# A change to a kernel

A Trainium2 kernel in Tile for eight cores. Each change is traced through the code before it is run; then its result is given, and at the end why.

## The inputs

From the reference program:

~~~python
D_MODEL = 1024
BATCH = 1
SEQ = 512
DEPTH = 2
N_A = DEPTH // 2
N_B = DEPTH - N_A
PLE_DIM = 256
SSM_WIDTH = D_MODEL
SSM_GROUP = 16
SSM_GROUPS = SSM_WIDTH // SSM_GROUP
SSM_STATE = 64
SSM_CHUNK = 128
DT_MIN = 0.001
DT_MAX = 0.1
HEAD_DIM = 64
V_DIM = 2 * HEAD_DIM
N_HEADS = D_MODEL // V_DIM
ATTN_WIDTH = N_HEADS * V_DIM
Q_BLOCK = 128
REL_BUCKETS = 32
REL_MAX_EXACT = REL_BUCKETS // 2
REL_MAX_DIST = 128
EPS = 1e-6
NEG_INF = -1e30
kernel_name = "yoco_s5_diffattn_hybrid"
_drawn_inputs = setup_float32
def setup_float32(seed: int = 0) -> dict:
    key = jax.random.key(0)
    ks = iter(jax.random.split(key, 40))
    def nrm(shape, std):
        return jax.random.normal(next(ks), shape, jnp.float32) * std
    def gain(shape):
        return 1.0 + nrm(shape, 0.02)
    E, G, P, C = SSM_WIDTH, SSM_GROUPS, SSM_STATE, SSM_GROUP
    inp = {}
    inp['x'] = nrm((BATCH, SEQ, D_MODEL), 1.0)
    inp['p'] = nrm((DEPTH, BATCH, SEQ, PLE_DIM), 1.0)
    inp['a_norm_g'] = gain((N_A, D_MODEL))
    inp['a_w_in'] = nrm((N_A, D_MODEL, 2 * E), D_MODEL ** -0.5)
    inp['a_lam_re'] = -0.5 + nrm((N_A, G, P), 0.01)
    inp['a_lam_im'] = jnp.float32(math.pi) * jnp.arange(P, dtype=jnp.float32) + nrm((N_A, G, P), 0.01)
    inp['a_log_dt'] = jax.random.uniform(next(ks), (N_A, G), jnp.float32, math.log(DT_MIN), math.log(DT_MAX))
    inp['a_b_re'] = nrm((N_A, G, P, C), (2 * C) ** -0.5)
    inp['a_b_im'] = nrm((N_A, G, P, C), (2 * C) ** -0.5)
    inp['a_c_re'] = nrm((N_A, G, C, P), 0.5)
    inp['a_c_im'] = nrm((N_A, G, C, P), 0.5)
    inp['a_d'] = nrm((N_A, E), 1.0)
    inp['a_w_glu'] = nrm((N_A, E, 2 * E), E ** -0.5)
    inp['a_w_out'] = nrm((N_A, E, D_MODEL), E ** -0.5)
    inp['kv_norm_g'] = gain((D_MODEL,))
    inp['w_k'] = nrm((D_MODEL, N_HEADS * 2 * HEAD_DIM), D_MODEL ** -0.5)
    inp['w_v'] = nrm((D_MODEL, N_HEADS * V_DIM), D_MODEL ** -0.5)
    inp['k_norm_g'] = gain((HEAD_DIM,))
    inp['b_norm_g'] = gain((N_B, D_MODEL))
    inp['b_w_in'] = nrm((N_B, D_MODEL, N_HEADS * 2 * HEAD_DIM + ATTN_WIDTH), D_MODEL ** -0.5)
    inp['b_q_norm_g'] = gain((N_B, HEAD_DIM))
    inp['b_lam_q1'] = nrm((N_B, HEAD_DIM), 0.1)
    inp['b_lam_k1'] = nrm((N_B, HEAD_DIM), 0.1)
    inp['b_lam_q2'] = nrm((N_B, HEAD_DIM), 0.1)
    inp['b_lam_k2'] = nrm((N_B, HEAD_DIM), 0.1)
    inp['b_subln_g'] = gain((N_B, V_DIM))
    inp['b_w_out'] = nrm((N_B, ATTN_WIDTH, D_MODEL), ATTN_WIDTH ** -0.5)
    inp['rel_bias'] = nrm((REL_BUCKETS, N_HEADS), 0.5)
    inp['ple_w_proj'] = nrm((DEPTH, PLE_DIM, D_MODEL), 0.5 * PLE_DIM ** -0.5)
    inp['ple_w_gate'] = nrm((DEPTH, D_MODEL, D_MODEL), D_MODEL ** -0.5)
    return inp
def setup_float32(seed=0):
    import zlib
    import numpy as np
    out = dict(_drawn_inputs(seed))
    spreads = {}
    factors = {'a_norm_g': 7.872,
     'a_lam_re': 8.0,
     'kv_norm_g': 5.733,
     'k_norm_g': 8.0,
     'b_norm_g': 5.893,
     'b_q_norm_g': 8.0,
     'b_lam_q1': 5.462,
     'b_lam_k1': 8.0,
     'b_subln_g': 8.0}
    for name, (base, spread) in spreads.items():
        noise = np.random.default_rng([zlib.crc32(name.encode()), seed]).standard_normal(out[name].shape)
        drawn = base * np.exp(spread * noise) if base else spread * noise
        out[name] = __import__('jax').numpy.asarray(drawn.astype(out[name].dtype))
    for name, factor in factors.items():
        out[name] = (out[name] * factor).astype(out[name].dtype)
    return out
def setup_inputs():
    return {k: jnp.asarray(v).astype(jnp.bfloat16) for k, v in setup_float32(0).items()}
~~~

## The kernel

This version passes the check below. Parts that the changes do not touch are left out, as marked.

~~~python
import math
import ml_dtypes
import numpy as np
import concourse.bass as bass
import concourse.tile as tile
from concourse import mybir
from concourse.replica_groups import PhysicalAddress, get_dma_mask_from_physical, logical_to_physical_core_id
F32 = mybir.dt.float32
F16 = mybir.dt.float16
BF = mybir.dt.bfloat16
A = mybir.AluOpType
AF = mybir.ActivationFunctionType
AX = mybir.AxisListType
GROUPS = [list(range(8))]
EPS = 1e-6
LAM_INIT = 0.8 - 0.6 * math.exp(-0.3)
TWO_PI = 6.283185
def input_shard_spec():
    s = ("core_a", "core_b", "hbm")
    return {
        "x": (None, s, None),
        "p": (None, None, s, None),
# ... lines 23 to 34 left out
def _bucket(rel):
    n = max(rel, 0)
    if n < 16:
        return n
    nf = np.float32(n)
    v = np.log(nf / np.float32(16)) / np.float32(math.log(128 / 16)) * np.float32(16)
    return min(16 + int(np.float32(v)), 31)
# ... lines 42 to 57 left out
def kernel(tc, ins, outs):
    nc = tc.nc
    out = outs[0]
    V, S, G, PE, SP = nc.vector, nc.scalar, nc.gpsimd, nc.tensor, nc.sync
# ... lines 62 to 67 left out
    with ExitStack() as es:
# ... lines 69 to 72 left out
        dr = es.enter_context(tc.tile_pool(name="dr", bufs=1, space=bass.MemoryType.DRAM))
        es.enter_context(nc.allow_non_contiguous_dma(reason="small parameter layouts"))
        es.enter_context(nc.allow_low_precision(reason="fp16 activations"))
        def bank(name, shape=None, dt=F32):
            return ps.tile(shape or [128, 512], dt, name=name, tag="b")
        ET = mybir.EngineType
# ... lines 79 to 82 left out
        AG = dict(repeat="R p f -> S p R f")
        A2A = dict(rearrange="R p S f -> S p R f")
        def open_(dsts, stream):
            cm = tc.collective(replica_groups=GROUPS, shared_outs=dsts, sems=len(dsts), stream=stream)
            return cm, cm.__enter__(), dsts
        def push(opened, first, srcs, **kw):
            cm, cc, dsts = opened
            these = list(zip(dsts[first:], srcs, cc.sems[first:]))
            incs = [cc.remote_dma_broadcast_einops(d, s_, remote_sem=rs, **kw) for d, s_, rs in these]
            for (d, _, rs), inc in zip(these, incs):
                cc.wait_inc(rs, inc, acquire=[d])
        def send_(opened, srcs, between=None, **kw):
            cm, cc, dsts = opened
            incs = []
            for d, s_, rs in zip(dsts, srcs, cc.sems):
                if incs and between:
                    between()
                incs.append(cc.remote_dma_broadcast_einops(d, s_, remote_sem=rs, **kw))
            for d, rs, inc in zip(dsts, cc.sems, incs):
                cc.wait_inc(rs, inc, acquire=[d])
            cm.__exit__(None, None, None)
        xt0 = sb.tile([128, 2, 8, 4, 64], F16, name="xt0")
        yallt = sb.tile([128, 2, 8, 256], F16, name="yallt")
        yall = [yallt[:, h] for h in range(2)]
        y2a = sb.tile([128, 8, 64], F16, name="y2a")
        xallt = sb.tile([128, 4, 8, 2, 64], F16, name="xallt")
        xall = [xallt[:, i] for i in range(4)]
        stall = sb.tile([128, 8, 2, 64], F16, name="stall")
        o2a = sb.tile([128, 8, 64], F16, name="o2a")
        V1 = sb.tile([16, 128], BF, name="V1")
        ldt = sb.tile([4, 2], BF, name="ldt")
        cst = sb.tile([128, 73], F32, name="cst")
        bt = sb.tile([128, 2, 4, 16], BF, name="bt")
        ct_n = sb.tile([128, 2, 64], BF, name="ct_n")
        xo = sb.tile([64, 1024], BF, name="xo")
        idb = sb.tile([128, 128], BF, name="idb")
        SP.dma_start(out=xo[:], in_=ins["x"][0])
        S.dma_start(out=idb[:], in_=id_d[:, :])
        SP.dma_start(out=V1[0:4, :], in_=ins["a_lam_re"][0].rearrange("(q g) p -> q (g p)", g=2))
        SP.dma_start(out=V1[4:8, :], in_=ins["a_lam_im"][0].rearrange("(q g) p -> q (g p)", g=2))
        S.dma_start(out=V1[8:16, :], in_=ins["a_norm_g"][0].rearrange("(k p) -> k p", p=128))
        G.dma_start(out=ldt[:], in_=ins["a_log_dt"][0, :].rearrange("(q g) -> q g", g=2))
        G.dma_start(out=cst[:], in_=cst_d[:, :])
        c0 = open_([xt0[:, h].rearrange("p r k t -> p r (k t)") for h in range(2)], "c0")
        pid = SP.partition_id()
        wuz = sb.tile([128, 8, 2, 128], BF, name="wuz", tag="wa")
# ... lines 129 to 135 left out
        wproj = sb.tile([128, 2, 2, 1024], BF, name="wproj")
        V2 = sb.tile([20, 128], BF, name="V2")
        rb = sb.tile([33, 1], BF, name="rb")
        lv = sb.tile([1, 4, 64], BF, name="lv")
# ... lines 140 to 148 left out
        dum = sb.tile([128, 1], F32, name="dum")
        V.memset(dum[:], 1.0)
        dum2 = sb.tile([128, 1], F32, name="dum2")
        def preload(f):
            S.activation(dum2[:], dum[:], f)
        preload(AF.Exp)
        W = sb.tile([128, 2, 9, 2, 16, 4], F16, name="W")
        KB = sb.tile([128, 8, 128], F16, name="KB")
        XW = sb.tile([128, 2, 8, 4, 2, 16], F16, name="XW")
        id16 = sb.tile([128, 128], F16, name="id16")
        ones = sb.tile([128, 128], BF, name="ones")
        bones = sb.tile([128, 128], BF, name="bones")
        k64 = sb.tile([1, 128], BF, name="k64")
# ... lines 162 to 164 left out
        wm = sb.tile([128, 512], BF, name="wm")
# ... lines 166 to 168 left out
        mgc = sb.tile([128, 2], F32, name="mgc")
# ... lines 170 to 173 left out
        S4 = [psS.tile([128, 512], F32, name=f"S4{i}", tag=f"S4{i}") for i in range(4)]
        wbank = [S4[0][:]]
        def warm(n):
            for _ in range(n):
                PE.matmul(wbank[0], lhsT=ones[:], rhs=wm[:], start=True, stop=True)
        ncst = cst[:, 0:9]
        mcst = cst[:, 9:73]
        ssx = sb.tile([64, 1], F32, name="ssx")
        rsx = sb.tile([64, 1], F32, name="rsx")
        junk = rot.tile([128, 1024], BF, name="junk", tag="big")
        xn = sb.tile([64, 1024], F16, name="xn")
        ldw = sb.tile([4, 2, 64], BF, name="ldw")
        V.tensor_copy(ldw[:], ldt[:].unsqueeze(2).to_broadcast([4, 2, 64]))
        V.scalar_tensor_tensor(junk[0:64, :], xo[:], 1.0, xo[:], A.mult, A.mult, accum_out=ssx[:])
        vps = bank("vps", [128, 20], BF)
        warm(3)
        PE.transpose(vps[:, 0:16], V1[:], idb[0:16, 0:16])
        PE.transpose(vps[:, 16:20], ldw[:].rearrange("q g p -> q (g p)"), idb[0:4, 0:4])
        warm(6)
        pv = sb.tile([128, 20], F32, name="pv")
        V.tensor_copy(pv[:], vps[:])
        V.tensor_copy(id16[:], idb[:])
        lr, li, g_a, ld = pv[:, 0:4], pv[:, 4:8], pv[:, 8:16], pv[:, 16:20]
        dt_ = sb.tile([128, 4], F32, name="dt_")
        S.activation(dt_[:], ld, AF.Exp)
        aa = sb.tile([128, 4], F32, name="aa")
        th = sb.tile([128, 4], F32, name="th")
        na = sb.tile([128, 9, 4], F32, name="na")
        mg = sb.tile([128, 9, 4], F32, name="mg")
        MAGIC = 12582912.0
        angS = sb.tile([128, 2, 36], F32, name="angS")
        rndS = sb.tile([128, 2, 36], F32, name="rndS")
# ... lines 206 to 208 left out
        hvx = sb.tile([64, 1], F32, name="hvx")
        ntx = sb.tile([64, 1], F32, name="ntx")
# ... lines 211 to 225 left out
        scS = sb.tile([128, 2, 36], F32, name="scS")
        S.activation(scS[:], angS[:], AF.Sin, scale=TWO_PI)
        t8 = sb.tile([128, 4], F32, name="t8")
        t8r = sb.tile([128, 4], F32, name="t8r")
# ... lines 230 to 232 left out
        ang = sb.tile([128, 2, 256], F32, name="ang")
        rnd = sb.tile([128, 2, 256], F32, name="rnd")
# ... lines 235 to 241 left out
        fm = sb.tile([128, 8, 4], F32, name="fm")
# ... lines 243 to 249 left out
        pw = sb.tile([128, 2, 36], F32, name="pw")
# ... lines 251 to 255 left out
        pws = sb.tile([128, 3, 9, 4], F16, name="pws")
        xh0 = [sb.tile([128, 4, 64], F16, name=f"xh0{h}") for h in range(2)]
        xtp = [bank(f"xtp{h}", [128, 4, 64], F16) for h in range(2)]
        for k in range(8):
            PE.transpose(xtp[k // 4][:, k % 4], xn[:, k * 128 : (k + 1) * 128], id16[0:64, 0:64])
        warm(3)
        V.tensor_tensor(
            xh0[0][:], xtp[0][:], g_a[:, 0:4].unsqueeze(2).to_broadcast([128, 4, 64]), A.mult
# ... lines 264 to 278 left out
        R = sb.tile([128, 4, 2, 64], F32, name="R")
        def rot_setup():
            G.tensor_copy(
                R[:].rearrange("p q r k -> p q (r k)"),
                mg[:, 8].unsqueeze(2).to_broadcast([128, 4, 128]),
            )
            G.memset(R[:, :, :, 0:1], 0.0)
            G.tensor_tensor(ang[:, 0], ang[:, 0], rnd[:, 0], A.subtract)
        send_(c0, [xh0[h][:].rearrange("p k t -> p (k t)") for h in range(2)], between=rot_setup, **AG)
        c1 = open_(yall, "c1")
        wg = sb.tile([128, 8, 2, 128], BF, name="wg")
        pt = sb.tile([64, 2, 256], BF, name="pt")
        wout = sb.tile([128, 8, 1024], BF, name="wout", tag="wo")
        wgate = sb.tile([128, 8, 1024], BF, name="wgate", tag="wgt")
        wkv = sb.tile([128, 8, 2, 128], BF, name="wkv")
        wqz = sb.tile([128, 8, 2, 128], BF, name="wqz")
        oh = sb.tile([33, 640], BF, name="oh")
        sel = sb.tile([16, 512], BF, name="sel")
        S.copy(pt[0:1, 0, 0:1], xh0[1][0:1, 3, 63:64])
        SP.dma_start(out=pt[:], in_=ins["p"][:, 0].rearrange("l t d -> t l d"))
        wglu = ins["a_w_glu"][0].rearrange("(k p) n -> p k n", p=128)
# ... lines 300 to 309 left out
        sc = sb.tile([128, 3, 4, 64], F16, name="sc")
# ... lines 311 to 315 left out
        CP = sb.tile([128, 2, 16, 4], BF, name="CP")
        for g2 in range(2):
            pr = slice(64 * g2, 64 * g2 + 64)
            S.copy(
                CP[pr].rearrange("p r c q -> p r q c"),
                ctp[pr].rearrange("p r (q g c) -> p r q g c", q=4, g=2)[:, :, :, g2],
# ... lines 322 to 326 left out
        gg = sb.tile([128, 7, 8, 4], F32, name="gg")
# ... lines 328 to 335 left out
        TX = sb.tile([128, 4, 8, 4, 16], F16, name="TX")
        def cprod(eng, dst, coef, mat, n):
            eng.tensor_tensor(
                dst,
                coef.unsqueeze(3).to_broadcast([128, n, 4, 16]),
                mat.unsqueeze(1).to_broadcast([128, n, 4, 16]),
                A.mult,
            )
        def cadd(eng, dst, T, r):
            for g2 in range(2):
                pr = slice(64 * g2, 64 * g2 + 64)
                eng.tensor_tensor(
                    dst[pr, r, :, :, g2].rearrange("p n q c -> p (n q) c"),
                    T[pr, 2 * r].rearrange("p n q c -> p (n q) c"),
                    T[pr, 2 * r + 1].rearrange("p n q c -> p (n q) c"),
                    A.add,
                )
        XS = sb.tile([128, 2, 8, 128], F16, name="XS")
        def xs_transpose(xp, r, n0, n1):
            for n in range(n0, n1):
                PE.transpose(xp[:, n - n0], XW[:, r, n].rearrange("p q g c -> p (q g c)"), id16[:])
        def wprod(eng, dst, coef, mat):
            eng.tensor_tensor(
                dst,
                coef.unsqueeze(2).to_broadcast([128, 9, 16, 4]),
                mat.unsqueeze(1).to_broadcast([128, 9, 16, 4]),
                A.mult,
            )
        def wadd(eng, r):
            for g2 in range(2):
                pr = slice(64 * g2, 64 * g2 + 64)
                eng.tensor_tensor(
                    W[pr, r, :, g2].rearrange("p n c q -> p n (c q)"),
                    TW[pr, 2 * r].rearrange("p n c q -> p n (c q)"),
                    TW[pr, 2 * r + 1].rearrange("p n c q -> p n (c q)"),
                    A.add,
                )
        TW = sb.tile([128, 4, 9, 16, 4], F16, name="TW", tag="wb")
# ... lines 374 to 382 left out
        wprod(V, TW[:, 2], pws[:, 2], CP[:, 1])
        warm(4)
        pu = bank("pu")
        def pu_half(h):
            for k in range(4 * h, 4 * h + 4):
                PE.matmul(pu[:], lhsT=wuz[:, k, 0], rhs=xt0[:, k // 4, :, k % 4], start=k == 0, stop=k == 7)
        u = sb.tile([128, 8, 64], F16, name="u")
        pu_half(0)
        xp0 = bank("xp0", [128, 8, 128], F16)
        xs_transpose(xp0, 0, 0, 8)
        S.copy(XS[:, 0], xp0[:])
        pu_half(1)
        V.tensor_copy(u[:], pu[:].rearrange("p (k j) -> p j k", j=8))
        xp1 = [bank(f"xp1{h}", [128, 4, 128], F16) for h in range(2)]
        for h in range(2):
            xs_transpose(xp1[h], 1, 4 * h, 4 * h + 4)
        S.copy(XS[:, 1, 0:4], xp1[0][:])
        V.tensor_copy(XS[:, 1, 4:8], xp1[1][:])
        wprod(V, TW[:, 3], pws[:, 1], CP[:, 0])
# ... lines 402 to 413 left out
        Sv = sb.tile([128, 4, 2, 64], F16, name="Sv")
        for q in range(4):
            S.copy(Sv[:, q].rearrange("p r k -> p (r k)"), S4[q][:, 0:128])
        preload(AF.Gelu_apprx_tanh)
        P1 = sb.tile([128, 4, 2, 64], F16, name="P1")
        P2 = sb.tile([128, 4, 2, 64], F16, name="P2")
        gt = sb.tile([128, 4, 2, 64], F16, name="gt")
        H = sb.tile([128, 4, 2, 64], F16, name="H")
        Q1 = sb.tile([128, 4, 2, 64], F16, name="Q1")
        Q2 = sb.tile([128, 4, 2, 64], F16, name="Q2")
        def hv(t_, h):
            return t_[:, 2 * h : 2 * h + 2]
        def fl(t_, h):
            return hv(t_, h).rearrange("p q r k -> p (q r k)")
        def rotate(d1, d2, src, h):
            sch = sc[:, :, 2 * h : 2 * h + 2]
            V.tensor_tensor(hv(d2, h)[:, :, 0], hv(src, h)[:, :, 1], sch[:, 0], A.mult)
            V.tensor_tensor(hv(d2, h)[:, :, 1], hv(src, h)[:, :, 0], sch[:, 2], A.mult)
            V.tensor_tensor(
                hv(d1, h), hv(src, h), sch[:, 1].unsqueeze(2).to_broadcast([128, 2, 2, 64]), A.mult
            )
# ... lines 435 to 446 left out
        pv2 = sb.tile([128, 20], F32, name="pv2")
        S.copy(pv2[:], vp2[:])
        g_kv, g_b = pv2[:, 0:8], pv2[:, 8:16]
        g_sub, g_q, g_k, dcol = (pv2[:, 16 + i : 17 + i] for i in range(4))
        pz = bank("pz")
        def pz_part(k0, k1):
            for k in range(k0, k1):
                PE.matmul(pz[:], lhsT=wuz[:, k, 1], rhs=xt0[:, k // 4, :, k % 4], start=k == 0, stop=k == 7)
# ... lines 455 to 466 left out
        for q in range(4):
            rows = slice(32 * q, 32 * q + 32)
            S.copy(KB[rows, :, 32 * q : 32 * q + 32], kp[rows])
        did = sb.tile([128, 128], F16, name="did")
        G.tensor_scalar(did[:], id16[:], dcol, None, A.mult)
        G.tensor_tensor(KB[:, 0], KB[:, 0], did[:], A.add)
        tz = sb.tile([128, 512], F32, name="tz", tag="f2a")
# ... lines 474 to 492 left out
        y = [sb.tile([128, 256], F16, name=f"y{h}") for h in range(2)]
# ... lines 494 to 499 left out
        zz = sb.tile([128, 512], F32, name="zz", tag="f2b")
        V.scalar_tensor_tensor(zz[:], tz[:], 1.0, pz[:], A.add, A.mult)
        def transpose_own(dst, src, n, ident, dt, scale=1.0):
            tp = bank("tpo", [128, n, 64], dt)
            for k in range(n):
                PE.transpose(tp[:, k], src[:, k * 128 : (k + 1) * 128], ident[0:64, 0:64])
            S.mul(dst, tp[:], scale)
        xoT = sb.tile([128, 8, 64], BF, name="xoT")
        transpose_own(xoT[:], xo[:], 8, idb, BF)
        pTt = []
        for l in range(2):
            pT = sb.tile([128, 2, 64], BF, name=f"pT{l}")
            transpose_own(pT[:], pt[:, l], 2, idb, BF, scale=1.0 - 0.5 * l)
            pTt.append(pT)
        pp = sb.tile([128, 8, 64], F16, name="pp")
        ppt = [sb.tile([128, 512], F16, name=f"ppt{l}") for l in range(2)]
        def ple_proj(l):
            pps = bank("pps", [128, 8, 64])
            for c in range(8):
                for k in range(2):
                    PE.matmul(
                        pps[:, c],
                        lhsT=wproj[:, l, k, c * 128 : (c + 1) * 128],
                        rhs=pTt[l][:, k],
                        start=k == 0,
                        stop=k == 1,
                    )
            S.mul(pp[:], pps[:], 0.5)
        def ple_tok(l, o_):
            for k in range(2):
                for a in range(2):
                    PE.matmul(
                        o_[64 * a : 64 * a + 64, :], lhsT=pTt[l][:, k],
                        rhs=wproj[:, l, k, 512 * a : 512 * a + 512], start=k == 0, stop=k == 1,
                    )
            S.mul(ppt[l][:], o_, 0.5 + 0.5 * l)
        warm(3)
        line = sb.tile([128, 640], BF, name="line")
        for h in range(2):
            lp = bank("lp", [128, 320])
            PE.matmul(
                lp[:], lhsT=rb[:].to_broadcast([33, 128]), rhs=oh[:, 320 * h : 320 * h + 320],
                start=True, stop=True,
            )
            S.copy(line[:, 320 * h : 320 * h + 320], lp[:])
        S.copy(wproj[0:1, 0, 0, 0:1], line[0:1, 639:640])
        SP.dma_start(out=wproj[:, 0], in_=ins["ple_w_proj"][0].rearrange("(k p) n -> p k n", p=128))
        SP.dma_start(out=wgate[:, 0:3], in_=wgt_r[:, 0:3])
        scr = dr.tile([128 * 640], BF, name="scr")
        TB = sb.tile([128, 512], BF, name="TB")
        skew = scr[127 : 127 + 128 * 639].rearrange("(p f) -> p f", f=639)[:, 0:512]
        lp2 = sb.tile([1, 2, 64], F32, name="lp2")
        V.tensor_tensor(lp2[:], lv[:, 0::2], lv[:, 1::2], A.mult)
        lse = sb.tile([1, 2], F32, name="lse")
        V.reduce_sum(lse[:], lp2[:], axis=AX.X)
        gsub = sb.tile([128, 1], F32, name="gsub")
        V.tensor_scalar(gsub[:], g_sub, 0.5 * (1.0 - LAM_INIT), None, A.mult)
        gq8 = sb.tile([128, 1], F32, name="gq8")
        V.tensor_scalar(gq8[:], g_q, 0.125, None, A.mult)
        y2 = sb.tile([128, 8, 64], F16, name="y2")
        y2f = y2[:].rearrange("p s f -> p (s f)")
        for h in range(2):
            pgb = bank("pgb", [128, 256])
            pga = bank("pga", [128, 256])
            for k in range(8):
                PE.matmul(pgb[:], lhsT=wg[:, k, 1], rhs=yall[h][:, k], start=k == 0, stop=k == 7)
            for k in range(8):
                PE.matmul(pga[:], lhsT=wg[:, k, 0], rhs=yall[h][:, k], start=k == 0, stop=k == 7)
            tb = rot.tile([128, 256], F32, name="tb")
            S.activation(tb[:], pgb[:], AF.Tanh, scale=0.5)
            ts_ = slice(256 * h, 256 * h + 256)
            V.scalar_tensor_tensor(tb[:], tb[:], 1.0, zz[:, ts_], A.add, A.mult)
            V.scalar_tensor_tensor(y2f[:, ts_], tb[:], 0.25, pga[:], A.mult, A.mult)
        ple_proj(0)
        ple_tok(0, bank("ppk")[:])
        warm(2)
        send_(c2, [y2[:]], **A2A)
        c3 = open_(
            [xall[i].rearrange("p r k t -> p r (k t)") for i in range(4)] + [stall[:].rearrange("p r s t -> p r (s t)")],
            "c3",
        )
        V.tensor_copy(wgate[0:1, 3, 0:1], y2[0:1, 7, 63:64])
        SP.dma_start(out=wgate[:, 3:4], in_=wgt_r[:, 3:4])
        SP.dma_start(out=wgate[:, 4:8], in_=wgt_r[:, 4:8])
        SP.dma_start(out=scr[:].rearrange("(p f) -> p f", f=640), in_=line[:])
        SP.dma_start(out=wkv[:, :, 0, :], in_=ins["w_k"].rearrange("(k p) n -> p k n", p=128))
        bwin = ins["b_w_in"][0].rearrange("(k p) n -> p k n", p=128)
        SP.dma_start(out=wqz[:, :, 0], in_=bwin[:, :, bass.ds(pid * 128, 128)])
        wkvf = sb.tile([128, 8, 2, 128], F16, name="wkvf")
        wqzf = sb.tile([128, 8, 2, 128], F16, name="wqzf", tag="wb")
        def square64(sq, xs, h):
            S.activation(sq[:, 4 * h : 4 * h + 4], xs, AF.Square)
        def sumsq64(sp_, sq, h):
            for c in range(4 * h, 4 * h + 4):
                PE.matmul(sp_[:], lhsT=ones[:], rhs=sq[:, c], start=c == 0, stop=c == 7)
        def meansq64(sp_, name):
            ms = sb.tile([128, 64], F32, name=name + "ms")
            V.tensor_scalar(ms[:], sp_[:], 1.0 / 1024, EPS, A.mult, A.add)
            return ms
        def mm64(o_, w, act, c0, c1):
            for c in range(c0, c1):
                for k in range(8):
                    PE.matmul(
                        o_[:, c - c0],
                        lhsT=w[:, k, c * 128 : (c + 1) * 128],
                        rhs=act[:, k],
                        start=False,
                        stop=k == 7,
                        skip_group_check=True,
                    )
        def layer_tail(res, wo, act, wgt, name, middle):
            x1 = sb.tile([128, 8, 64], F16, name=name + "x1", tag="tx1")
            sq = sb.tile([128, 8, 64], BF, name=name + "sq1", tag="tsq")
            nss = bank(name + "ss", [128, 1])
            for h in range(2):
                cs = slice(4 * h, 4 * h + 4)
                po = bank(name + "po", [128, 4, 64])
                res(po, h)
                mm64(po, wo, act, 4 * h, 4 * h + 4)
                square64(sq, po[:], h)
                V.tensor_copy(x1[:, cs], po[:])
            def sums(h):
                for c in range(4 * h, 4 * h + 4):
                    for a in range(2):
                        PE.matmul(
                            nss[64 * a : 64 * a + 64], lhsT=sq[:, c], rhs=ones[:, 0:1], start=c == 0, stop=c == 7
                        )
            sums(0)
            pg = [bank(name + f"pg{i}", [128, 256]) for i in range(2)]
            def gate(k0, k1, i):
                for k in range(k0, k1):
                    for a in range(2):
                        PE.matmul(
                            pg[i][64 * a : 64 * a + 64], lhsT=x1[:, k],
                            rhs=wgt[:, k, 512 * a + 256 * i : 512 * a + 256 * i + 256],
                            start=k == 0, stop=k == 7,
                        )
            gate(0, 4, 0)
            sums(1)
            middle(x1)
            gate(0, 4, 1)
            gate(4, 8, 0)
            gate(4, 8, 1)
            ms, hv_, rs, nt_ = (sb.tile([128, 1], F32, name=name + nm) for nm in ("ms", "hv", "rs", "nt"))
            V.tensor_scalar(ms[:], nss[:], 4.0 / 1024, 4.0 * EPS, A.mult, A.add)
            V.tensor_scalar(rs[:].bitcast(I32), ms[:].bitcast(I32), -0.5, 1597463007.0, A.mult, A.add)
            V.tensor_scalar(hv_[:], ms[:], -0.5, None, A.mult)
            for _ in range(2):
                V.scalar_tensor_tensor(nt_[:], rs[:], rs[:], hv_[:], A.mult, A.mult)
                V.scalar_tensor_tensor(rs[:], nt_[:], 1.5, rs[:], A.add, A.mult)
            ths = [rot.tile([128, 256], F16, name=name + "th", tag="tth") for _ in range(2)]
            for i in range(2):
                S.activation(ths[i][:], pg[i][:], AF.Tanh, scale=rs[:])
            return ths
        def gated(l, th, i):
            V.tensor_tensor(th[:], th[:], ppt[l][:, 256 * i : 256 * i + 256], A.mult)
        x2a = sb.tile([128, 2, 2, 2, 64], F16, name="x2a")
        x2t = [x2a[:, i].rearrange("p c a t -> p (c a) t") for i in range(2)]
        kt = lambda k: 4 * (k % 2) + k // 2
        xp = sb.tile([128, 8, 64], F16, name="xp", tag="txp")
        def res_a(po, h):
            PE.matmul(
                po[:].rearrange("p c t -> p (c t)"), lhsT=idb[:],
                rhs=xoT[:, 4 * h : 4 * h + 4].rearrange("p c t -> p (c t)"), start=True, stop=False, skip_group_check=True,
            )
        def res_b(po, h):
            for i in range(2):
                PE.matmul(
                    po[:, 2 * i : 2 * i + 2], lhsT=id16[:], rhs=x2a[:, i, :, h], start=i == 0, stop=False,
                    skip_group_check=True,
                )
        ths = layer_tail(
            res_a, wout, y2a, wgate, "A",
            lambda x1: G.tensor_tensor(xp[:], x1[:], pp[:], A.add),
        )
        warm(1)
        for i in range(2):
            gated(0, ths[i], i)
        for i in range(2):
            tx = bank("tx", [128, 2, 2, 64])
            for c in range(2):
                PE.matmul(
                    tx[:, c].rearrange("p a t -> p (a t)"), lhsT=ths[i][:, 128 * c : 128 * c + 128], rhs=id16[:],
                    start=c == 0, stop=c == 1, skip_group_check=True,
                )
            for c in range(2):
                V.tensor_tensor(x2a[:, i, c], tx[:, c], xp[:, 2 * i + c :: 4], A.add)
        push(c3, 0, [x2a[:, i // 2, i % 2].rearrange("p a t -> p (a t)") for i in range(4)], **AG)
        def fold(eng, dst, src, g, i, h):
            kv = lambda t: t.rearrange("p (a h c) i n -> p h a c i n", a=2, h=2)[:, h, :, :, i]
            eng.tensor_tensor(
                kv(dst[:]), kv(src[:]),
                g.rearrange("p (a h c) -> p h a c", a=2, h=2)[:, h].unsqueeze(3).to_broadcast([128, 2, 2, 128]),
                A.mult,
            )
        sq2 = sb.tile([128, 8, 64], BF, name="sq2", tag="tsq")
        n2ss = bank("n2ss", [128, 64])
        for h in range(2):
            square64(sq2, x2t[h], h)
            sumsq64(n2ss, sq2, h)
        preload(AF.Sqrt)
        warm(3)
        fold(V, wkvf, wkv, g_kv, 0, 0)
        ms2 = meansq64(n2ss, "n2")
        iv2 = sb.tile([128, 64], F32, name="iv2")
        st = sb.tile([128, 2, 64], F16, name="st")
        V.reciprocal(iv2[:], ms2[:])
        V.tensor_scalar(st[:, 1].bitcast(BF), ms2[:], EPS, None, A.mult)
        S.activation(st[:, 0], iv2[:], AF.Sqrt)
        S.copy(wkv[0:1, 0, 1, 0:1], st[0:1, 0, 0:1])
        SP.dma_start(out=wkv[:, :, 1, :], in_=ins["w_v"].rearrange("(k p) n -> p k n", p=128))
        SP.dma_start(out=TB[:], in_=skew)
        SP.dma_start(out=wqz[:, :, 1], in_=bwin[:, :, bass.ds(pid * 128 + 1024, 128)])
        push(c3, 4, [st[:].rearrange("p s t -> p (s t)")], **AG)
        c3[0].__exit__(None, None, None)
        for k in (2, 3, 6, 7):
            G.tensor_scalar(wqzf[:, k, 0], wqz[:, k, 0], g_b[:, k : k + 1], None, A.mult)
        c4 = open_([o2a[:]], "c4")
        r2all = stall[:, :, 0]
        e2row = stall[0:1, :, 1].bitcast(BF)
        fold(V, wqzf, wqz, g_b, 0, 0)
        fold(V, wkvf, wkv, g_kv, 0, 1)
        e2c = sb.tile([1, 512], BF, name="e2c")
        V.tensor_copy(e2c[:].rearrange("o (r t) -> o r t", r=8), e2row)
        fold(V, wkvf, wkv, g_kv, 1, 0)
        fold(V, wkvf, wkv, g_kv, 1, 1)
        wout2 = sb.tile([128, 8, 1024], BF, name="wout2", tag="wo")
        wgate2 = sb.tile([128, 8, 1024], BF, name="wgate2", tag="wgt")
        SP.dma_start(out=wout2[:], in_=ins["b_w_out"][0].rearrange("(k p) n -> p k n", p=128))
        SP.dma_start(out=wproj[:, 1], in_=ins["ple_w_proj"][1].rearrange("(k p) n -> p k n", p=128))
        SP.dma_start(out=wgate2[:], in_=ins["ple_w_gate"][1].rearrange("(k p) n -> p k n", p=128))
        o2 = sb.tile([128, 8, 64], F16, name="o2")
        o2f = o2[:].rearrange("p s f -> p (s f)")
        stt, scr_ps = {}, {}
        lo, hi, al = slice(0, 256), slice(256, 512), slice(0, 512)
        pk, pq = bank("pk"), bank("pq")
        sqs = [sb.tile([128, 512], BF, name=nm + "sq") for nm in "kq"]
        raw = [sb.tile([128, 512], F32, name=nm + "raw", tag=t) for nm, t in (("k", "f2a"), ("q", "f2b"))]
        for h in range(4):
            for i, (o_, w) in enumerate(((pk, wkvf), (pq, wqzf))):
                for k in range(2):
                    PE.matmul(
                        o_[:], lhsT=w[:, kt(2 * h + k), 0], rhs=xall[h][:, :, k],
                        start=h + k == 0, stop=h == 3 and k == 1,
                    )
                if h == 3:
                    S.activation(sqs[i][:], o_[:], AF.Square)
        def proj(o_, w, k0, k1):
            for k in range(k0, k1):
                PE.matmul(o_[:], lhsT=w[:, kt(k), 1], rhs=xall[k // 2][:, :, k % 2], start=k == 0, stop=k == 7)
        kqss = bank("kqss", [128, 16])
        for t in range(4):
            PE.matmul(
                kqss[:, 4 * t : 4 * t + 4], lhsT=e2c[:, 128 * t : 128 * t + 128], rhs=k64[:, 0:4], start=t == 0,
                stop=False, skip_group_check=True,
            )
        def kq_sums(i):
            for t in range(4):
                PE.matmul(
                    kqss[:, 4 * t + 2 * i : 4 * t + 2 * i + 2], lhsT=sqs[i][:, 128 * t : 128 * t + 128],
                    rhs=bones[:, 0:128:64], start=False, stop=True, skip_group_check=True,
                )
        ivn = [sb.tile([128, 8], F32, name=f"ivn{i}") for i in range(2)]
        rn = [sb.tile([128, 8], F32, name=f"rn{i}") for i in range(2)]
        rhl = [sb.tile([128, 2, 8], BF, name=f"rhl{i}") for i in range(2)]
        rTs = [sb.tile([16, 128], BF, name=f"rTs{i}") for i in range(2)]
        kT = sb.tile([128, 512], F16, name="kT")
        qT = sb.tile([128, 512], F16, name="qT")
        pvt = bank("pvt")
        rT = bank("rT", [16, 2, 128], BF)
        vT = sb.tile([128, 8, 64], F16, name="vT")
        def rnorm(i):
            V.reciprocal(
                ivn[i][:].rearrange("p (t c) -> p t c", t=4),
                kqss[:].rearrange("p (t i c) -> p t i c", t=4, i=2)[:, :, i],
            )
            S.activation(rhl[i][:, 0], ivn[i][:], AF.Sqrt, scale=64.0)
            S.activation(rn[i][:], ivn[i][:], AF.Sqrt, scale=64.0)
            V.tensor_tensor(rhl[i][:, 1], rn[i][:], rhl[i][:, 0], A.subtract)
        def rspread(i):
            PE.transpose(rT[:, i], rhl[i][:].rearrange("p h n -> p (h n)"), idb[:])
            V.tensor_copy(rTs[i][:], rT[:, i])
        def rrows(i):
            for t in range(4):
                PE.matmul(
                    S4[2 + i][:, 128 * t : 128 * t + 128],
                    lhsT=sel[:, 128 * t : 128 * t + 128], rhs=rTs[i][:], start=True, stop=True,
                )
        def score_bias(St, b):
            for c in range(2):
                PE.matmul(
                    St[c], lhsT=idb[:], rhs=TB[:, 384 - 128 * b : 512], start=True, stop=False, skip_group_check=True
                )
        St3 = [S4[c][:] for c in range(2)]
        St2 = [S4[2 + c][:, 0:384] for c in range(2)]
        kq_sums(0)
        rnorm(0)
        proj(pvt, wkvf, 0, 2)
        S.mul(raw[0][:], pk[:], g_k)
        kq_sums(1)
        rnorm(1)
        S.mul(raw[1][:], pq[:], gq8[:])
        S.activation(lse[:], lse[:], AF.Exp)
        score_bias(St3, 3)
        rspread(0)
        proj(pvt, wkvf, 2, 4)
        rspread(1)
        rrows(0)
        proj(pvt, wkvf, 4, 5)
        rrows(1)
        proj(pvt, wkvf, 5, 8)
        V.tensor_tensor(kT[:], raw[0][:], S4[2][:], A.mult)
        for hs in (hi, lo):
            V.tensor_tensor(qT[:, hs], raw[1][:, hs], S4[3][:, hs], A.mult)
        V.tensor_tensor(vT[:], pvt[:].rearrange("p (r t) -> p r t", r=8), r2all, A.mult)
        for k in range(8):
            S.mul(wqzf[:, k, 1], wqz[:, k, 1], g_b[:, k : k + 1])
        nl1 = sb.tile([1, 1], F32, name="nl1")
        nl2 = sb.tile([1, 2], BF, name="nl2")
        nlam = sb.tile([128, 1], F32, name="nlam")
        G.tensor_tensor(nl1[:], lse[:, 1:2], lse[:, 0:1], A.subtract)
        G.tensor_scalar(nl1[:], nl1[:], -LAM_INIT, None, A.add)
        G.tensor_copy(nl2[:, 0:1], nl1[:])
        G.tensor_tensor(nl2[:, 1:2], nl1[:], nl2[:, 0:1], A.subtract)
        def scores(St, b):
            n = 128 * (b + 1)
            qs = slice(128 * b, 128 * b + 128)
            for c in range(2):
                d_ = slice(64 * c, 64 * c + 64)
                PE.matmul(St[c], lhsT=qT[d_, qs], rhs=kT[d_, 0:n], start=False, stop=True, skip_group_check=True)
            scr_ps[b] = St
        scores(St3, 3)
        score_bias(St2, 2)
        scores(St2, 2)
        pvb = bank("pvb")
        pv_ = pvb[:].bitcast(F16)[:, 0:512].rearrange("p (t d) -> p t d", t=4)
        vv = sb.tile([128, 4, 128], F16, name="vv")
        for t in range(4):
            PE.transpose(pv_[:, t], vT[:, 2 * t : 2 * t + 2].rearrange("p r t -> p (r t)"), id16[:])
        S.copy(vv[:], pv_)
        z_ = sb.tile([128, 8, 64], F32, name="z_")
        zf = z_[:].rearrange("p r t -> p (r t)")
        e_ = sb.tile([128, 512], F32, name="e_", tag="f2c")
        zz2 = sb.tile([128, 512], F32, name="zz2")
        SM = sb.tile([128, 4, 2], F32, name="SM")
        RR = sb.tile([128, 4, 2], F32, name="RR")
        rat = sb.tile([128, 4], F32, name="rat")
        SSO = sb.tile([128, 6, 4], F32, name="SSO")
        def exps(b):
            n = 128 * (b + 1)
            nm, St = stt[b], scr_ps[b]
            E = sb.tile([128, 2, n], F16, name=f"E{b}")
            for c in range(2):
                S.activation(
                    E[:, c], St[c], AF.Exp, bias=nm[:, c : c + 1], accum_out=SM[:, b, c : c + 1]
                )
            stt[b] = E
        def probs(b):
            n = 128 * (b + 1)
            E = stt[b]
            P = rot.tile([128, 512], BF, name="P")
            V.scalar_tensor_tensor(P[:, 0:n], E[:, 1], rat[:, b : b + 1], E[:, 0], A.mult, A.add)
            tp = S4[0 if b % 2 else 2][:].bitcast(BF)[:, 0:512].rearrange("p (k q) -> p k q", k=4)
            for kb in range(b + 1):
                PE.transpose(tp[:, kb], P[:, kb * 128 : kb * 128 + 128], idb[:])
            stt[b] = tp
        def pv_copy(b, copy):
            tp = stt[b]
            PT = rot.tile([128, 4, 128], BF, name="PT")
            copy(PT[:, 0 : b + 1], tp[:, 0 : b + 1])
            for kb in range(b + 1):
                PE.matmul(op[b], lhsT=PT[:, kb], rhs=vv[:, kb], start=kb == 0, stop=kb == b)
        def squares(b):
            sq = rot.tile([128, 128], BF, name="osq")
            S.activation(sq[:], op[b], AF.Square, accum_out=SSO[:, 0, b : b + 1])
        s10 = bank("s10")
        pz2 = bank("pz2")
        s1 = [s10, bank("s11")]
        St1 = [s1[c][:, 0:256] for c in range(2)]
        St0 = [s1[c][:, 256:384] for c in range(2)]
        op = {3: S4[1][:, 0:128], 2: S4[3][:, 0:128], 1: pvb[:, 256:384], 0: s1[1][:, 384:512]}
        for b, St in ((1, St1), (0, St0)):
            score_bias(St, b)
            scores(St, b)
        nlp = pvb[:, 384:385]
        for i in range(2):
            PE.matmul(nlp, lhsT=ones[0:1, :], rhs=nl2[:, i : i + 1], start=i == 0, stop=i == 1)
        proj(pz2, wqzf, 0, 8)
        def max_part(b, c):
            if c == 0:
                stt[b] = sb.tile([128, 2], F32, name=f"nm{b}")
            V.tensor_reduce(stt[b][:, c : c + 1], scr_ps[b][c], axis=AX.X, op=A.max, negate=True)
        def recip(b):
            V.reciprocal(RR[:, b, 1:2], SM[:, b, 1:2])
        def ratio(b):
            V.scalar_tensor_tensor(rat[:, b : b + 1], RR[:, b, 1:2], nlam[:], SM[:, b, 0:1], A.mult, A.mult)
        max_part(3, 0)
        max_part(3, 1)
        exps(3)
        max_part(2, 0)
        max_part(2, 1)
        exps(2)
        V.tensor_copy(nlam[:], nlp[:])
        recip(3)
        max_part(1, 0)
        ratio(3)
        max_part(1, 1)
        exps(1)
        probs(3)
        recip(2)
        max_part(0, 0)
        ratio(2)
        max_part(0, 1)
        exps(0)
        probs(2)
        pv_copy(3, S.copy)
        recip(1)
        V.tensor_tensor(z_[:], pz2[:].rearrange("p (r t) -> p r t", r=8), r2all, A.mult)
        ratio(1)
        probs(1)
        pv_copy(2, S.copy)
        S.activation(e_[:], zf, AF.Tanh, scale=0.5)
        G.tensor_scalar(e_[:], e_[:], 1.0, gsub[:], A.add, A.mult)
        G.tensor_tensor(zz2[:], e_[:], zf, A.mult)
        preload(AF.Sqrt)
        squares(3)
        recip(0)
        ratio(0)
        pv_copy(1, V.tensor_copy)
        probs(0)
        squares(2)
        pv_copy(0, V.tensor_copy)
        squares(1)
        squares(0)
        ss_, el, l0, r_ = (SSO[:, i] for i in range(4))
        V.tensor_copy(l0, SM[:, :, 0])
        V.scalar_tensor_tensor(el, l0, 128.0 * EPS, l0, A.mult, A.mult)
        warm(6)
        V.tensor_tensor(r_, ss_, el, A.add)
        V.reciprocal(r_, r_)
        S.activation(r_, r_, AF.Sqrt, scale=128.0)
        on = sb.tile([128, 4, 128], F16, name="on")
        for b in (0, 1, 2, 3):
            if b % 2:
                S.mul(on[:, b], op[b], r_[:, b : b + 1])
            else:
                V.tensor_scalar(on[:, b], op[b], r_[:, b : b + 1], None, A.mult)
        oT = [bank(f"oT{h}", [128, 2, 128], F16) for h in range(2)]
        for b in range(4):
            PE.transpose(oT[b // 2][:, b % 2], on[:, b], id16[:])
        for h in range(2):
            qs = slice(256 * h, 256 * h + 256)
            V.tensor_tensor(o2f[:, qs], oT[h][:].rearrange("p b q -> p (b q)"), zz2[:, qs], A.mult)
        send_(c4, [o2[:]], **A2A)
        preload(AF.Tanh)
        tpf = S4[2][:]
        ple_tok(1, tpf)
        warm(3)
        fallt = sb.tile([128, 2, 8, 256], BF, name="fallt", tag="wa2")
        fall = [fallt[:, i] for i in range(2)]
        gather = [tc.collective(replica_groups=GROUPS, shared_outs=fall, sems=2, stream="c5")]
        gather.append(gather[0].__enter__())
        xpt = sb.tile([128, 512], F16, name="xpt")
        def flip(x1):
            for c in range(4):
                for a in range(2):
                    PE.matmul(
                        tpf[64 * a : 64 * a + 64, 128 * c : 128 * c + 128], lhsT=x1[:, 4 * a + c], rhs=id16[:],
                        start=False, stop=True, skip_group_check=True,
                    )
            S.copy(xpt[:], tpf)
        ths = layer_tail(res_b, wout2, o2a, wgate2, "B", flip)
        for i in range(2):
            gated(1, ths[i], i)
            V.tensor_tensor(fall[i][:, 0], ths[i][:], xpt[:, 256 * i : 256 * i + 256], A.add)
        c5 = gather[1]
        for arm in tc.SwitchCoreId([ET.Pool], n=128):
            rank = arm.logical % 8
            first = arm.logical - rank
            chip = [logical_to_physical_core_id(first + r) for r in range(8)]
            to = PhysicalAddress.from_phys(chip[0])
            masks = [get_dma_mask_from_physical(c, chip[0]) for c in chip]
            if rank == 0:
                c5.wait_entry_barrier(synchronizes=fall)
                for f, sem in zip(fall, c5.sems):
                    c5.wait_inc(sem, sum(m.bit_count() for m in masks[1:]), acquire=[f[:]])
            else:
                for f, sem in zip(fall, c5.sems):
                    c5.remote_dma(
                        f[:, rank], f[:, 0], remote_sem=sem,
                        pid=to.pnc, routing_id=to.rid, dma_engine_mask=masks[rank],
                    )
        gather[0].__exit__(None, None, None)
        outr = out[0].rearrange("(r p) d -> p r d", p=64)
        with tc.If(pid == 0):
            for i in range(2):
                for a in range(2):
                    SP.dma_start(
                        out=outr[:, :, 512 * a + 256 * i : 512 * a + 256 * i + 256], in_=fall[i][64 * a : 64 * a + 64]
                    )
~~~

## The check

Each version is built for the chip and then run in the instruction-level simulator with its race detector on. The run must end, and the outputs must be finite and agree with the reference within bounds. A version can fail by a data race, a semaphore race, a deadlock, NaN or inf, wrong values, a read of memory that it has not written, or a refusal by the build. The simulator fills memory that was never written with NaN and refuses most reads of bytes that still belong to an earlier tile. Tile gives a tile its slot at its first write; tiles of one tag take their slots in the order in which the code first writes them, while other ready work may be reordered; a deadlock over slots is found when the kernel is built.

## Change 1, to the kernel above

~~~diff
--- before.py
+++ after.py
@@ -698,8 +698,8 @@
             square64(sq2, x2t[h], h)
             sumsq64(n2ss, sq2, h)
         preload(AF.Sqrt)
-        warm(3)
         fold(V, wkvf, wkv, g_kv, 0, 0)
+        fold(V, wqzf, wqz, g_b, 0, 0)
         ms2 = meansq64(n2ss, "n2")
         iv2 = sb.tile([128, 64], F32, name="iv2")
         st = sb.tile([128, 2, 64], F16, name="st")
@@ -712,17 +712,16 @@
         SP.dma_start(out=wqz[:, :, 1], in_=bwin[:, :, bass.ds(pid * 128 + 1024, 128)])
         push(c3, 4, [st[:].rearrange("p s t -> p (s t)")], **AG)
         c3[0].__exit__(None, None, None)
-        for k in (2, 3, 6, 7):
-            G.tensor_scalar(wqzf[:, k, 0], wqz[:, k, 0], g_b[:, k : k + 1], None, A.mult)
         c4 = open_([o2a[:]], "c4")
         r2all = stall[:, :, 0]
         e2row = stall[0:1, :, 1].bitcast(BF)
-        fold(V, wqzf, wqz, g_b, 0, 0)
         fold(V, wkvf, wkv, g_kv, 0, 1)
+        fold(V, wqzf, wqz, g_b, 0, 1)
         e2c = sb.tile([1, 512], BF, name="e2c")
         V.tensor_copy(e2c[:].rearrange("o (r t) -> o r t", r=8), e2row)
-        fold(V, wkvf, wkv, g_kv, 1, 0)
-        fold(V, wkvf, wkv, g_kv, 1, 1)
+        order = [kt(k) for k in range(8)]
+        for k in order:
+            G.tensor_scalar(wkvf[:, k, 1], wkv[:, k, 1], g_kv[:, k : k + 1], None, A.mult)
         wout2 = sb.tile([128, 8, 1024], BF, name="wout2", tag="wo")
         wgate2 = sb.tile([128, 8, 1024], BF, name="wgate2", tag="wgt")
         SP.dma_start(out=wout2[:], in_=ins["b_w_out"][0].rearrange("(k p) n -> p k n", p=128))
@@ -765,8 +764,8 @@
         rTs = [sb.tile([16, 128], BF, name=f"rTs{i}") for i in range(2)]
         kT = sb.tile([128, 512], F16, name="kT")
         qT = sb.tile([128, 512], F16, name="qT")
+        rT = bank("rT", [16, 2, 128], BF)
         pvt = bank("pvt")
-        rT = bank("rT", [16, 2, 128], BF)
         vT = sb.tile([128, 8, 64], F16, name="vT")
         def rnorm(i):
             V.reciprocal(
@@ -794,26 +793,23 @@
         St2 = [S4[2 + c][:, 0:384] for c in range(2)]
         kq_sums(0)
         rnorm(0)
-        proj(pvt, wkvf, 0, 2)
         S.mul(raw[0][:], pk[:], g_k)
+        score_bias(St3, 3)
         kq_sums(1)
         rnorm(1)
         S.mul(raw[1][:], pq[:], gq8[:])
         S.activation(lse[:], lse[:], AF.Exp)
-        score_bias(St3, 3)
         rspread(0)
-        proj(pvt, wkvf, 2, 4)
         rspread(1)
         rrows(0)
-        proj(pvt, wkvf, 4, 5)
         rrows(1)
-        proj(pvt, wkvf, 5, 8)
         V.tensor_tensor(kT[:], raw[0][:], S4[2][:], A.mult)
         for hs in (hi, lo):
             V.tensor_tensor(qT[:, hs], raw[1][:, hs], S4[3][:, hs], A.mult)
-        V.tensor_tensor(vT[:], pvt[:].rearrange("p (r t) -> p r t", r=8), r2all, A.mult)
-        for k in range(8):
+        for k in order[0:5]:
             S.mul(wqzf[:, k, 1], wqz[:, k, 1], g_b[:, k : k + 1])
+        for k in order[5:8]:
+            G.tensor_scalar(wqzf[:, k, 1], wqz[:, k, 1], g_b[:, k : k + 1], None, A.mult)
         nl1 = sb.tile([1, 1], F32, name="nl1")
         nl2 = sb.tile([1, 2], BF, name="nl2")
         nlam = sb.tile([128, 1], F32, name="nlam")
@@ -831,12 +827,10 @@
         scores(St3, 3)
         score_bias(St2, 2)
         scores(St2, 2)
+        proj(pvt, wkvf, 0, 4)
         pvb = bank("pvb")
         pv_ = pvb[:].bitcast(F16)[:, 0:512].rearrange("p (t d) -> p t d", t=4)
         vv = sb.tile([128, 4, 128], F16, name="vv")
-        for t in range(4):
-            PE.transpose(pv_[:, t], vT[:, 2 * t : 2 * t + 2].rearrange("p r t -> p (r t)"), id16[:])
-        S.copy(vv[:], pv_)
         z_ = sb.tile([128, 8, 64], F32, name="z_")
         zf = z_[:].rearrange("p r t -> p (r t)")
         e_ = sb.tile([128, 512], F32, name="e_", tag="f2c")
@@ -872,18 +866,20 @@
         def squares(b):
             sq = rot.tile([128, 128], BF, name="osq")
             S.activation(sq[:], op[b], AF.Square, accum_out=SSO[:, 0, b : b + 1])
-        s10 = bank("s10")
+        s1 = [bank("s10"), bank("s11")]
         pz2 = bank("pz2")
-        s1 = [s10, bank("s11")]
         St1 = [s1[c][:, 0:256] for c in range(2)]
         St0 = [s1[c][:, 256:384] for c in range(2)]
         op = {3: S4[1][:, 0:128], 2: S4[3][:, 0:128], 1: pvb[:, 256:384], 0: s1[1][:, 384:512]}
         for b, St in ((1, St1), (0, St0)):
             score_bias(St, b)
             scores(St, b)
+        proj(pvt, wkvf, 4, 8)
         nlp = pvb[:, 384:385]
         for i in range(2):
             PE.matmul(nlp, lhsT=ones[0:1, :], rhs=nl2[:, i : i + 1], start=i == 0, stop=i == 1)
+        for t in range(4):
+            PE.transpose(pv_[:, t], vT[:, 2 * t : 2 * t + 2].rearrange("p r t -> p (r t)"), id16[:])
         proj(pz2, wqzf, 0, 8)
         def max_part(b, c):
             if c == 0:
@@ -899,12 +895,14 @@
         max_part(2, 0)
         max_part(2, 1)
         exps(2)
+        V.tensor_tensor(vT[:], pvt[:].rearrange("p (r t) -> p r t", r=8), r2all, A.mult)
         V.tensor_copy(nlam[:], nlp[:])
         recip(3)
         max_part(1, 0)
         ratio(3)
         max_part(1, 1)
         exps(1)
+        S.copy(vv[:], pv_)
         probs(3)
         recip(2)
         max_part(0, 0)
~~~

### Trace

1. Hunks in diff order.
 - Hunk 1: removes `warm(3)` (PE writes to `S4[0]`); adds `fold(V, wqzf, wqz, g_b, 0, 0)` ahead of `meansq64`.
 - Hunk 2: removes the four GpSimd multiplies into `wqzf[:, k, 0]`; the V folds now cover `wqzf` with h = 0 and h = 1. The value part of `wkvf` goes from two V folds to eight GpSimd multiplies in `order`.
 - Hunk 3: swaps the `bank(...)` calls of `rT` and `pvt`.
 - Hunk 4: removes all `proj(pvt, ...)` pieces there, moves `score_bias(St3, 3)` up, removes the multiply that writes `vT`, and splits the `wqzf[:, k, 1]` scaling between S and G.
 - Hunk 5: adds `proj(pvt, wkvf, 0, 4)`; removes the four transposes of `vT` into `pv_` and the copy to `vv`.
 - Hunk 6: reorders the `bank` calls to s10, s11, pz2; adds `proj(pvt, wkvf, 4, 8)` and puts the four transposes after the `nlp` matmuls.
 - Hunk 7: adds the multiply writing `vT` after `exps(2)`, and `S.copy(vv[:], pv_)` after `exps(1)`.

2. Does the new folding still write all of `wqzf[:, :, 0]`? `fold` views the k axis as `(a h c)` with a=2, h=2, so k = 4a + 2h + c. h=0 gives 0, 1, 4, 5. h=1 gives 2, 3, 6, 7, exactly the set the removed GpSimd loop covered. The source `wqz[:, :, 0]` is loaded by the SP DMA issued after `c3 = open_`, before both folds in code. `g_b` is a slice of `pv2`, copied earlier. Full coverage, written before `pq` reads it.

3. Is the earlier write of `wqzf`, tagged "wb", safe against `TW` of the same tag? `TW` is last used in the SSM section, printed far above the fold, and its first write precedes. The slot passes on `TW`'s release, and nothing between the new position and the old one feeds that release. No fault shows here.

4. Does `order` cover all k? `kt(k) = 4*(k % 2) + k // 2` gives 0, 4, 1, 5, 2, 6, 3, 7: a permutation of 0..7. `wkvf[:, k, 1]` is written for each before any `proj(pvt, ...)` in code. The source `wkv[:, :, 1, :]` is loaded by the SP DMA in the `st` section, ahead. For `wqzf[:, k, 1]`, `order[0:5]` is on S and `order[5:8]` on G: 0, 4, 1, 5, 2 and 6, 3, 7, eight in all, before `proj(pz2, wqzf, 0, 8)`. All operands are in SBUF, and `g_b[:, k : k + 1]` and `g_kv[:, k : k + 1]` are [128, 1] F32 scalars, so GpSimd touches no PSUM.

5. Does the earlier `score_bias(St3, 3)` collide with anything? It writes `S4[0]` and `S4[1]` with `start=True`, N = 512. Between it and `scores(St3, 3)` come `kq_sums(1)` (bank `kqss`), `rspread` (bank `rT`) and `rrows` (`S4[2]`, `S4[3]`). No `warm` lies between, so `S4[0]` keeps its bias. The accumulating `scores` with `start=False` then adds to set bits. Closed.

6. What becomes of `pvt` as an accumulation group? `proj(pvt, wkvf, 0, 4)` runs k = 0..3 with `start=k == 0`; `proj(pvt, wkvf, 4, 8)` runs k = 4..7 with `stop=k == 7`. Between them PE writes `St1` and `St0`, which are other tiles of tag "b". `pvt` holds its own bank, so the Trainium skill's rule that a `first_mm` clears a whole 2 KiB bank on its quadrants is not triggered on it. The sum over eight k is complete after the second call.

7. Who writes `vT` before its first read? The tile call `vT = sb.tile([128, 8, 64], F16, name="vT")` stays. The old write was `V.tensor_tensor(vT[:], pvt[:]..., r2all, A.mult)` after the `qT` loop, and the old read came later, after `pvb = bank("pvb")`. In the new code, the order of statements is:
 - `proj(pvt, wkvf, 4, 8)`
 - two `nlp` matmuls
 - `for t in range(4): PE.transpose(pv_[:, t], vT[:, 2 * t : 2 * t + 2]..., id16[:])`
 - `proj(pz2, wqzf, 0, 8)`
 - definitions of `max_part`, `recip`, `ratio`
 - `max_part(3, 0)`, `max_part(3, 1)`, `exps(3)`, `max_part(2, 0)`, `max_part(2, 1)`, `exps(2)`
 - `V.tensor_tensor(vT[:], pvt[:]..., r2all, A.mult)`.
 The transposes are plain statements, not inside a function called later; they are issued where they stand. The first trip, t = 0, reads `vT[:, 0:2]`; the middle trip t = 2 reads `vT[:, 4:6]`; the last, t = 3, reads `vT[:, 6:8]`. None of these bytes has been written under that name.

8. Could dependency tracking put the multiply ahead anyway? Dependencies are recorded from the access history as instructions are traced. At the transpose no write to `vT` exists, so there is no read-after-write edge. The later multiply is instead ordered after the transposes as a write after a read. So every legal schedule keeps the transposes first. Moreover a tile gets its slot at its first write, so at the transposes `vT` owns no slot. The name has no second writer in the printed lines; searching `vT[` finds only the transposes and this multiply.

9. What follows from it? Either the read is refused at once as a read of a tile that has no written data, or the simulator supplies NaN bytes or bytes of an earlier tile. `pv_` would then be copied to `vv` and multiplied by `PT` into every `op[b]`; NaN would reach `on`, `o2` and the output. The multiply's good `vT` is never read by anything afterwards. The first event is the unwritten read itself.

10. Remaining place: slots of tag "b". The pool's `bufs` is in left-out lines. First writes in code order now run pk, pq, kqss, rT, pvt, s10, s11, pvb, pz2. `S4` takes four banks; if four remain for tag "b", s10, s11 and pvb follow the releases of pq, kqss and rT. Then `pz2` needs pvt's bank, freed by the multiply into `vT`. That multiply waits for `pvt` and, as traced, the transposes, both ahead of `proj(pz2, ...)` on PE; the V work before it needs only scores already issued. No cycle shows under that count. The order rT before pvt is consistent with the writes: `rspread(0)` precedes `proj(pvt, wkvf, 0, 4)`.

11. Remaining place: `pvb`. The `nlp` matmuls start and finish in column 384 before the transposes fill the first 256 F32 columns of the same bank. The transposes clear bits, not the `nlp` data, and the group is already ended. `V.tensor_copy(nlam[:], nlp[:])` reads finished data, and `op[1]` starts its own group after `S.copy(vv[:], pv_)`. No harm.

12. Weighing. The folds, the splits and the bank order hold on the printed lines. The moved transposes read `vT` ahead of its only writer, on every schedule. This is met before any NaN could be seen in an output. The forecast is a failure by a read of memory never written; a builder refusal or NaN further on is the lesser alternative.

Verdict before the run: it reads memory that it has not written, or goes out of bounds (chance of passing: 3 in 100).

### Result

The version produced NaN or inf.

~~~text
concourse.bass_interp.WorkerFailure: Worker process crashed during simulation: 1 (exit code 1), 2 (exit code 1), 3 (exit code 1), 4 (exit code 1), 5 (exit code 1), 6 (exit code 1), 7 (exit code 1), 8 (exit code 1)
Worker 1 raised bass_rust.NonfiniteError: pvb_1047 has 65536 nan elements, 100%
(The other workers' errors are in this exception's `raised`, and on stderr.)
~~~

## Trying a fix

Steps 7 to 9 found it: the transposes read `vT` ahead of its only write. The 65536 NaN elements of `pvb_1047` match 128 partitions by 512 F16 elements, the whole `pv_` view that `S.copy(vv[:], pv_)` reads. The transposes must follow the multiply, which can stay late.

~~~diff
--- before.py
+++ after.py
@@ -879,6 +879,4 @@
         for i in range(2):
             PE.matmul(nlp, lhsT=ones[0:1, :], rhs=nl2[:, i : i + 1], start=i == 0, stop=i == 1)
-        for t in range(4):
-            PE.transpose(pv_[:, t], vT[:, 2 * t : 2 * t + 2].rearrange("p r t -> p (r t)"), id16[:])
         proj(pz2, wqzf, 0, 8)
         def max_part(b, c):
@@ -897,4 +895,6 @@
         exps(2)
         V.tensor_tensor(vT[:], pvt[:].rearrange("p (r t) -> p r t", r=8), r2all, A.mult)
+        for t in range(4):
+            PE.transpose(pv_[:, t], vT[:, 2 * t : 2 * t + 2].rearrange("p r t -> p (r t)"), id16[:])
         V.tensor_copy(nlam[:], nlp[:])
         recip(3)
~~~

Each transpose now has a traced write of `vT` before it, and `S.copy(vv[:], pv_)` still follows. `pvb` is still first written by the `nlp` matmuls, so the slot order is unchanged. `pz2` may wait for the slot of `pvt`, but the multiply that frees it needs nothing from `pz2`. The transposes leave the data in column 384 alone. The remaining risk is a second fault that the NaN stop hid; it seems small. Chance of passing: 88 in 100.

The patched version passed the check.

The pass confirms that the transposes complete correctly once they stand behind the multiply, and that no further fault showed in the check. The patch cures the fault; the patched version was not run on a chip. It gives up only the place of the transposes before `proj(pz2, wqzf, 0, 8)`. No run tested any other hunk alone. The forecast's wait of `pz2` for the slot of `pvt` rests on the left-out `bufs`.

## Why change 1 failed

The deciding rule, that a consumer must stand after its producer in the code, comes from Tile's access history; the NaN fill is the checker's. Before the change the multiply into `vT` stood ahead of `pvb = bank("pvb")` and the transposes, so the order of the code protected them. On a chip the harm is real by the printed code: `vv` would be built from whatever bytes lay in `vT`, and every `op[b]` uses `vv`.

The trace in hindsight. Step 7 decided it: the transposes "are issued where they stand". Step 8 closed the escape through reordering.

Step 12 is false in its ranking: "NaN further on is the lesser alternative". The reported event is NaN, in `pvb`, before any output. Step 9 had listed NaN beside an immediate refusal; the result settles that doubt. Its path on to `on` and `o2` is not run.

Step 10 rests on an unseen `bufs`. Step 3 rests partly on left-out uses of `TW`. The patched version keeps the early folds, the engine splits, the early `score_bias(St3, 3)` and the split `pvt` sum of steps 2 to 6, and the bank order of step 10, and it passes, so together they hid no second fault that the check can show.

To carry over. When a change moves the instruction that produces a tile, or one that consumes it, check that every consumer of that value still stands after the producer in the code, since Tile records dependencies in that order and will not turn an early read into a later one.
